# A change to a kernel

A Trainium2 kernel in raw Bass. Each change is traced through the code before it is run; then its result is given, and at the end why.

## The inputs

From the reference program:

~~~python
D_MODEL = 1024
BATCH = 1
SEQ = 256
DEPTH = 1
DEC_BATCH = 8
DEC_SEQ = 1
PAST_LEN = 2048
PAGE_SIZE = 128
MLA_HEADS = 8
Q_LORA = 256
KV_LORA = 128
QK_NOPE = 128
QK_ROPE = 64
V_HEAD = 128
ROPE_THETA = 10000.0
ATTN_SCALE = (QK_NOPE + QK_ROPE) ** -0.5
Q_BLOCK = 128
GLA_HEADS = 4
GLA_DK = 128
GLA_DV = 256
GLA_RANK = 16
GLA_TAU = 16.0
GLA_CHUNK = 64
N_MEM = 256
MEM_HEADS = 4
MEM_HEAD_DIM = 128
N_EXPERTS = 32
TOP_K = 4
D_FF = 1024
SWIGLU_LIMIT = 7.0
SWIGLU_ALPHA = 1.702
EPS = 1e-6
MLA_V_WIDTH = MLA_HEADS * V_HEAD
GLA_K_WIDTH = GLA_HEADS * GLA_DK
GLA_V_WIDTH = GLA_HEADS * GLA_DV
MEM_WIDTH = MEM_HEADS * MEM_HEAD_DIM
IN_SPLITS = (Q_LORA, KV_LORA, QK_ROPE, GLA_K_WIDTH, GLA_K_WIDTH, GLA_V_WIDTH, GLA_V_WIDTH, GLA_RANK, D_MODEL, D_MODEL)
D_IN = Q_LORA + KV_LORA + QK_ROPE + 2 * GLA_K_WIDTH + 2 * GLA_V_WIDTH + GLA_RANK + 2 * D_MODEL
kernel_name = "hybrid_mla_gla_moe_decode_step"
~~~

The reference program's inputs, by name, type and shape:

~~~text
x_prompt: float32 [1, 256, 1024]
x_sample: float32 [8, 1, 1024]
cache_kv_latent: float32 [1, 160, 128, 128]
cache_k_rope: float32 [1, 160, 128, 64]
state_gla: float32 [1, 8, 4, 128, 256]
cache_mem_k: float32 [1, 8, 256, 4, 128]
cache_mem_v: float32 [1, 8, 256, 4, 128]
page_table: int32 [8, 16]
mem_prompt: float32 [1, 256, 1024]
g_attn: float32 [1, 1024]
w_in: float32 [1, 1024, 5584]
g_q: float32 [1, 256]
g_kv: float32 [1, 128]
w_uq: float32 [1, 256, 1536]
w_uk: float32 [1, 128, 8, 128]
w_uv: float32 [1, 128, 8, 128]
w_a2: float32 [1, 16, 512]
b_a: float32 [1, 512]
g_gla: float32 [1, 256]
w_o_mla: float32 [1, 1024, 1024]
w_o_gla: float32 [1, 1024, 1024]
w_out: float32 [1, 1024, 1024]
g_mem: float32 [1, 1024]
w_mk: float32 [1, 1024, 512]
w_mv: float32 [1, 1024, 512]
g_cross: float32 [1, 1024]
w_mq: float32 [1, 1024, 512]
w_mo: float32 [1, 512, 1024]
g_ffn: float32 [1, 1024]
w_router: float32 [1, 1024, 32]
b_router: float32 [1, 32]
w_gate_up: float32 [1, 32, 1024, 2048]
b_gate_up: float32 [1, 32, 2048]
w_down: float32 [1, 32, 1024, 1024]
b_down: float32 [1, 32, 1024]
g_final: float32 [1024]
~~~

## The kernel

This version passes the check below. Parts that the changes do not touch are left out, as marked.

~~~python
from contextlib import ExitStack
import numpy as np
import concourse.bass as bass
from concourse import mybir
ALU = mybir.AluOpType
ACT = mybir.ActivationFunctionType
F32 = mybir.dt.float32
I32 = mybir.dt.int32
U32 = mybir.dt.uint32
AX = mybir.AxisListType.X
P = 128
D = 1024
KC = D // P
PROMPT, SAMPLE = 256, 8
T = PROMPT + SAMPLE
TILES = [(0, 128), (128, 128), (256, 8)]
H_MLA, NOPE, ROPE, LORA = 8, 128, 64, 128
H_GLA, DK, DV, CH = 4, 128, 256, 64
NCH = PROMPT // CH
H_MEM, NMEM = 4, 256
NE, TOPK, DFF = 32, 4, 1024
CAP = 64
MAX_PASS = -(-T // CAP)
PAST, PAGE, NPAGES = 2048, 128, 16
EPS = 1e-6
# ... lines 26 to 30 left out
TRUNK_SLOTS, MOE_SLOTS = 4, 6
C_CQ, C_CKV, C_KR, C_GQ, C_GK, C_GV, C_GG, C_GA, C_ZM, C_ZG = 0, 256, 384, 448, 960, 1472, 2496, 3520, 3536, 4560
GAINS = {"g_attn": 0, "g_mem": 8, "g_cross": 16, "g_ffn": 24, "g_final": 32, "g_q": 40, "g_kv": 42, "g_gla": 43, "b_a": 45}
# ... lines 34 to 78 left out
LIN = (["cq0", "cq1", "ckv", "kr", "rotk"] + [f"mk{h}" for h in range(4)] + ["mv0", "mv1"]
# ... lines 80 to 83 left out
       + ["ga"]
       + [f"la{h}" for h in range(4)] + [f"gg{b}" for b in range(6)] + [f"A{c}" for c in range(4)]
       + [f"kv{n}" for n in range(8)] + ["gg6", "gg7", "spick"]
       + [f"go{n}" for n in range(8)]
       + [f"zm{c}" for c in range(8)] + [f"zg{c}" for c in range(8)]
# ... lines 89 to 95 stand in the diff
TURN = ([f"x{c}" for c in range(8)] + ["gains0", "gains1", "uk0", "uk1"] + [f"m{c}" for c in range(8)]
        + ["mkt0", "mkt1", "ckvt", "krt"]
        + [f"K{n}_{g}" for n in range(12) for g in range(3)] + [f"P0_{c}" for c in range(4)]
        + [f"K{n}_{g}" for n in range(12, 16) for g in range(3)] + [f"P1_{c}" for c in range(4)]
        + [f"pt{u}" for u in range(16)]
        + [f"v{n}" for n in range(10)] + ["ks"] + [f"ko{c}" for c in range(4)]
        + ["xq"] + [f"pt{u}" for u in range(16, 24)]
        + [f"hn{n}" for n in range(6)] + ["cwt"] + [f"y{n}" for n in range(6)])
TI = {n: i for i, n in enumerate(TURN)}
# ... lines 105 to 109 left out
EXPERT_SLOT = (3, 1, 2, 4, 5, 0)
def before_in_slot(n):
    return [i for i in range(n) if RING_SLOT[i] == RING_SLOT[n]]
def build(nc, ins, outs, consts, gains):
    (x_prompt, x_sample, cache_lat, cache_rope, state_gla, mem_k_in, mem_v_in, page_table, mem_prompt, w_in,
     w_uq, w_uk, w_uv, w_a2, w_o_mla, w_o_gla, w_out, w_mk, w_mv, w_mq, w_mo,
     w_router, b_router, w_gate_up, b_gate_up, w_down, b_down) = ins
    (y_prompt, y_sample, o_lat_p, o_rope_p, o_state_p, o_memk_p, o_memv_p, o_lat_s, o_rope_s, o_state_s) = outs
    ctx = ExitStack()
    with ctx:
        sems = {}
        def S(name):
            if name not in sems:
                sems[name] = ctx.enter_context(nc.semaphore("s_" + name))
            return sems[name]
        def sb(name, n, dt=F32, p=P):
            return ctx.enter_context(nc.sbuf_tensor(name, [p, n], dt))
        B = [ctx.enter_context(nc.psum_tensor(f"bank{i}", [P, 512], F32)) for i in range(8)]
# ... lines 128 to 135 left out
        whole = sb("npass", 4, I32)
# ... lines 137 to 139 left out
        ident, ones = con("ident"), con("ones")
        def slot(n):
            return ring[:, n * SLOT:(n + 1) * SLOT]
# ... lines 143 to 145 left out
        X = ring[:, 4 * SLOT:6 * SLOT]
# ... lines 147 to 183 left out
        def turn_bank(name):
            return TURN_BANKS[TI[name] % 2]
        def turn_sem(name):
            return S("turned_by_dve" if TI[name] % 2 == 0 else "turned_by_act")
        def turned(eng, name):
            eng.wait_ge(turn_sem(name), TI[name] // 2 + 1)
        def lin_done(eng, name):
            eng.wait_ge(S("product_out"), LI[name] + 1)
        def lin_full(eng, name):
            eng.wait_ge(S("product_full"), LI[name] + 1)
        def normed_done(eng, k, c=None):
            eng.wait_ge(S("normed"), sum(NORM_CHUNKS[j] for j in range(1, k)) + (NORM_CHUNKS[k] if c is None else c + 1))
        def squares_before(k):
            return sum(KC if j in BY_CHUNK else 1 for j in range(1, k))
        def w_ready(eng, name):
            n = RI[name]
            eng.wait_ge(S(f"slot{RING_SLOT[n]}_loaded"), 16 * (len(before_in_slot(n)) + 1))
# ... lines 201 to 244 left out
        acc = view(17000, 2112, T)
        hn_tok = view(4160, 3072, D)
        mo_ = [7232]
        def moe_buf(n, b=None):
            v = view(mo_[0], n, b)
            mo_[0] += n
            return v
# ... lines 252 to 263 stand in the diff
        curp, curw, cureye = moe_buf(12, 4), moe_buf(6, 2), moe_buf(4)
        logits = moe_buf(96)
# ... lines 266 to 276 stand in the diff
        def _(sp):
            def into(n, nk, cols):
                return slot(n)[:, 0:nk * cols].rearrange("p (c n) -> p c n", c=nk)
            trunk = {"in_a": (w_cols(w_in, 0, 448), 8, 448), "mk": (w_cols(w_mk, 0, 512), 8, 512), "mv": (w_cols(w_mv, 0, 512), 8, 512),
                     "uq": (w_cols(w_uq, 0, 1536), 2, 1536),
# ... lines 282 to 289 left out
            sp.dma_start(C[:, 0:cut], consts[:, 0:cut]).then_inc(S("units_loaded"), 16)
            for tt, (t0, n) in enumerate(TILES):
                src = x_prompt[0, t0:t0 + n, :] if tt < 2 else x_sample[:, 0, :]
                sp.dma_start(x_tok[0:n, tt, :], src).then_inc(S("x_loaded"), 16)
            sp.dma_start(gain_rows[0:N_GAINS, :], gains).then_inc(S("gains_loaded"), 16)
            for n, (name, _) in enumerate(RING):
                if name == "zm0":
                    lin_full(sp, "pv3")
                elif before_in_slot(n):
                    lin_full(sp, RING[before_in_slot(n)[-1]][1])
                src, nk, cols = trunk[name]
                sp.dma_start(into(RING_SLOT[n], nk, cols), src).then_inc(S(f"slot{RING_SLOT[n]}_loaded"), 16)
                if name == "in_a":
# ... lines 303 to 332 stand in the diff
                dst = y_prompt[0, t0:t0 + n, :] if tt < 2 else y_sample[:, 0, :]
                sp.dma_start(dst, y_tok[0:n, tt, :]).then_inc(S("y_stored"), 16)
            sp.wait_ge(S("y_stored"), 48)
        @block.gpsimd
        def _(pool):
# ... lines 338 to 371 left out
            for n in range(4, 16):
                pool.wait_ge(S("turn_full"), TI[f"K{n - 4}_2"] + 1)
                gather_past(n, True)
            for n in range(16):
                if n < 4:
                    pool.wait_ge(S("turn_full"), TI[f"K{n + 12}_2"] + 1)
# ... lines 378 to 394 left out
            pool.wait_ge(S("state_p_out"), 16)
            lin_full(pool, "og7")
            for b in range(8):
                pool.dma_start(Kx[:, b], mem_k_in[0, b].rearrange("(t p) h d -> p t (h d)", p=P)).then_inc(S(f"xkeys{b}"), 16)
            lin_full(pool, "wo7")
# ... lines 400 to 408 stand in the diff
        @block.tensor
        def _(pe):
            order = [0, 0]
            def open_bank(name):
                assert LIN[order[0]] == name, name
# ... lines 414 to 416 left out
            def lin(name, parts, width, m=P):
                open_bank(name)
                for j, (l, r) in enumerate(parts):
                    mm = nc.tensor.matmul(lin_bank(name)[0:m, 0:width], l, r, start=(j == 0), stop=(j == len(parts) - 1))
                mm.then_inc(S("product_full"), 1)
            def turn(name, parts):
# ... lines 423 to 431 left out
                mm.then_inc(S("turn_full"), 1)
# ... lines 433 to 582 left out
            def unit_values(u):
# ... lines 584 to 588 left out
                if u < 16:
                    parts = [(ckv_tok[:, j, :], bufT[u % 2][:, j, :]) for j in range(kw // 128)]
                else:
                    parts = [(memv[:, j, 128 * h:128 * h + 128], bufT[u % 2][:, j, :]) for j in range(kw // 128)]
# ... lines 593 to 747 left out
            nc.tensor.transpose(lin_bank("xmax")[0:32, 0:P], xmxp[:, 0:32], ident).then_inc(S("product_full"), 1)
# ... lines 749 to 786 left out
            for i in range(6):
                tt, g = i // 2, i % 2
                t0, n = TILES[tt]
                turn(f"hn{i}", [(128 * j, n_T[:, 4 * g + j, t0:t0 + n]) for j in range(4)])
            pe.wait_ge(S("routed"), 3)
            for tt, (t0, n) in enumerate(TILES):
# ... lines 793 to 821 stand in the diff
                for c in range(first, last):
                    if c >= 3:
# ... lines 824 to 874 stand in the diff
                norm_chunk(8, c)
            normed_done(pe, 8)
            for i in range(6):
                tt, g = i // 2, i % 2
                t0, n = TILES[tt]
                turn(f"y{i}", [(128 * j, n_T[:, 4 * g + j, t0:t0 + n]) for j in range(4)])
            assert order == [len(LIN), len(TURN)]
        @block.scalar
        def _(act):
            order = [0]
            steps = [0]
            def link(ins):
                steps[0] += 1
                ins.then_inc(S("act_step"), 1)
                act.wait_ge(S("act_step"), steps[0])
            def out(name, dst, func=ACT.Copy, m=P, width=T, src=None, **kw):
                assert LIN[order[0]] == name, name
                order[0] += 1
                lin_full(act, name)
                nc.scalar.activation(dst, lin_bank(name)[0:m, 0:width] if src is None else src, func, **kw).then_inc(S("product_out"), 1)
            def turn_out(name, parts):
                assert TI[name] % 2 == 1, name
                act.wait_ge(S("turn_full"), TI[name] + 1)
                for dst, m, (a, b) in parts:
                    ins = nc.scalar.copy(dst, turn_bank(name)[0:m, a:b])
                ins.then_inc(S("turned_by_act"), 1)
            def root(k, dst):
                act.wait_ge(S("inverse"), k)
                nc.scalar.activation(dst, dst, ACT.Sqrt).then_inc(S("rstd"), 1)
# ... lines 904 to 959 left out
            for q in range(4):
# ... lines 961 to 964 left out
                for c in range(2):
                    act.wait_ge(S("past_scores"), 2 * q + c + 1)
                    a = 1024 * (q % 2) + 512 * c
                    nc.scalar.copy(past[:, q // 2, a:a + 512], SCORE_BANKS[c][:]).then_inc(S("past_copied"), 1)
# ... lines 969 to 995 left out
            for u in range(16):
# ... lines 997 to 999 left out
                for name in AT_UNIT.get(u, []):
# ... lines 1001 to 1003 left out
                    else:
                        out(name, big2[:, :, PROMPT + 4 * i:PROMPT + 4 * i + 4],
                            src=lin_bank(name)[:, 0:32].rearrange("p (j h) -> p h j", j=4))
# ... lines 1007 to 1016 left out
            for n in range(10):
                if TI[f"v{n}"] % 2:
                    c, g = n // 2, n % 2
                    dst, m = (v_tok[:, c, 512 * g:512 * g + 512], CH) if n < 8 else (vs_tok[:, 512 * g:512 * g + 512], 8)
# ... lines 1021 to 1023 left out
            nc.scalar.activation(ge[:, :, PROMPT:T], gla[:, :, PROMPT:T], ACT.Exp, scale=1.0 / 16).then_inc(S("decays"), 1)
            act.wait_ge(S("to_chunk_end"), 4)
            nc.scalar.activation(gtmp[:, :, 0:PROMPT], gtmp[:, :, 0:PROMPT], ACT.Exp, scale=1.0 / 16)
            nc.scalar.activation(gb[:, :, 0:PROMPT], gb[:, :, 0:PROMPT], ACT.Exp, scale=-1.0 / 16).then_inc(S("k_factors"), 1)
# ... lines 1028 to 1032 left out
            nc.scalar.copy(o_smp, SCORE_BANK[:, 0:DV]).then_inc(S("o_sample"), 1)
# ... lines 1034 to 1040 left out
            for n in range(8):
                h, half = n // 2, n % 2
# ... lines 1043 to 1046 left out
            out("spick", gla_out.rearrange("p (h j) t -> p j h t", j=2)[:, :, :, PROMPT:T],
                src=lin_bank("spick")[:, 0:64].rearrange("p (j h b) -> p j h b", j=2, h=H_GLA))
# ... lines 1049 to 1097 left out
            for c in range(KC):
                out(f"mo{c}", big4[:, c, :])
            root(7, rstd2)
            for tt, (_, n) in enumerate(TILES):
                out(f"lg{tt}", logits[0:n, 32 * tt:32 * tt + 32], m=n, width=NE)
            for i in range(6):
# ... lines 1104 to 1110 stand in the diff
                                     accum_out=e4[0:n, 8 * tt + 4:8 * tt + 5]).then_inc(S("top_exp"), 1)
            for tt, (_, n) in enumerate(TILES):
# ... lines 1113 to 1152 stand in the diff
                    tt, g = i // 2, i % 2
                    n = TILES[tt][1]
                    turn_out(f"y{i}", [(y_tok[0:n, tt, 512 * g:512 * g + 512], n, (0, 512))])
            assert order[0] == len(LIN)
        @block.vector
        def _(dve):
            V = nc.vector
            steps = [0]
            def link(ins):
                steps[0] += 1
                ins.then_inc(S("dve_step"), 1)
                dve.wait_ge(S("dve_step"), steps[0])
            def turn_out(name, parts):
                assert TI[name] % 2 == 0, name
                dve.wait_ge(S("turn_full"), TI[name] + 1)
                for dst, m, (a, b) in parts:
                    ins = V.tensor_copy(dst, turn_bank(name)[0:m, a:b])
                ins.then_inc(S("turned_by_dve"), 1)
            def square(src, dst):
                V.tensor_tensor(dst, src, src, ALU.mult).then_inc(S("squares"), 1)
            def square_chunk(src, c, width):
                V.tensor_tensor(squares[:, c * width:(c + 1) * width], src, src, ALU.mult).then_inc(S("squares"), 1)
            def scale_by_rms(k, src, dst, gain, nchunk, width, dim, rs, groups=1):
                dve.wait_ge(S("square_sums"), k)
                for g in range(groups):
                    ins = V.tensor_scalar(rs[:, g, 0:width], B[4 + g][:, 0:width], 1.0 / dim, EPS, ALU.mult, ALU.add)
# ... lines 1179 to 1181 left out
                for c in range(nchunk * groups):
                    r = GAINS[gain] + c % nchunk
                    V.scalar_tensor_tensor(out=dst[:, c, :], in0=src[:, c, :], scalar=gT[:, r:r + 1], in1=rs[:, c // nchunk, 0:width],
                                           op0=ALU.mult, op1=ALU.mult).then_inc(S("normed"), 1)
# ... lines 1186 to 1200 left out
            for i in range(2):
                V.tensor_scalar(idx[:, i, :], SCORE_BANK[:, 0:8], con("within")[:, i:i + 1], 2.0, ALU.add, ALU.mult).then_inc(S("idx"), 1)
# ... lines 1203 to 1217 left out
            V.tensor_tensor(krT[0:64, :], krT[0:64, :], rotk[0:64, :], ALU.add).then_inc(S("k_roped"), 1)
# ... lines 1219 to 1225 left out
            V.tensor_tensor(big3[0:64], big3[0:64], big5[0:64], ALU.add).then_inc(S("q_roped"), 1)
# ... lines 1227 to 1243 left out
            def past_offset(g):
# ... lines 1245 to 1247 left out
                V.tensor_scalar(past_bias[:, g:g + 1], past_bias[:, g:g + 1], ATTN_SCALE, None, ALU.mult).then_inc(S("past_bias"), 1)
# ... lines 1249 to 1256 left out
            def past_out(g):
# ... lines 1258 to 1262 left out
                V.tensor_scalar(o_past[:, g, :], o_past[:, g, :], past_inv[:, g:g + 1], None, ALU.mult).then_inc(S("o_past"), 1)
# ... lines 1264 to 1278 left out
            def unit_scores(u):
# ... lines 1280 to 1292 left out
                V.tensor_reduce(nb[:, v:v + 1], s, AX, ALU.max, negate=True).then_inc(S("shifted"), 1)
            def unit_probs(u):
# ... lines 1295 to 1299 left out
                V.tensor_scalar(s, s, nb[:, 32 + v:33 + v], None, ALU.mult).then_inc(S("probs"), 1)
# ... lines 1301 to 1309 left out
            for n in range(10):
                if TI[f"v{n}"] % 2 == 0:
                    c, g = n // 2, n % 2
                    dst, m = (v_tok[:, c, 512 * g:512 * g + 512], CH) if n < 8 else (vs_tok[:, 512 * g:512 * g + 512], 8)
# ... lines 1314 to 1317 left out
            for b in range(8):
                V.tensor_scalar(k_rows[:, b, :], ks_tok, ident[64:72, 64 + b:65 + b], None, ALU.mult).then_inc(S("k_rows"), 1)
# ... lines 1320 to 1323 left out
            for h in range(4):
                V.tensor_tensor_scan(gb[:, h, 0:PROMPT], con("carry"), gla[:, h, 0:PROMPT], 0.0, ALU.mult, ALU.add).then_inc(S("cumulated"), 1)
# ... lines 1326 to 1332 left out
            V.tensor_tensor(gtmp[:, :, pr], gtmp[:, :, pr], gkT[:, :, pr], ALU.mult).then_inc(S("gla_kout"), 1)
            V.tensor_tensor(gkT[:, :, pr], gkT[:, :, pr], gb[:, :, pr], ALU.mult)
            V.tensor_tensor(gqT[:, :, pr], gqT[:, :, pr], ge[:, :, pr], ALU.mult).then_inc(S("gla_qk"), 1)
            for b in range(8):
# ... lines 1337 to 1340 left out
                for h in range(4):
                    ins = V.scalar_tensor_tensor(out=st[:, h, :], in0=st[:, h, :], scalar=ge[:, h, t:t + 1],
                                                 in1=B[5 + h // 2][:, DV * (h % 2):DV * (h % 2) + DV], op0=ALU.mult, op1=ALU.add)
                ins.then_inc(S("state_new"), 1)
# ... lines 1345 to 1347 left out
            V.tensor_tensor(AT3, AT3, bc(con("upto", CH)[:, None, :], [CH, 16, CH]), ALU.mult).then_inc(S("gla_scores"), 1)
# ... lines 1349 to 1352 left out
            for c in range(1, NCH):
                for h in range(4):
                    ins = V.scalar_tensor_tensor(out=states[:, h, c, :], in0=states[:, h, c - 1, :], scalar=ge[:, h, CH * c + CH - 1:CH * c + CH],
# ... lines 1356 to 1358 left out
            ins.then_inc(S("states_done"), 1)
# ... lines 1360 to 1364 left out
            V.tensor_tensor(gla_out, gla_out, silu_gg, ALU.mult).then_inc(S("gla_gated"), 1)
            lin_done(dve, "om7")
            link(V.tensor_tensor(mla_out, mla_out, sig_zm, ALU.mult))
            for c in range(KC):
                lin_done(dve, f"og{c}")
                link(V.tensor_tensor(big2[:, c, :], big2[:, c, :], sig_zg[:, c, :], ALU.mult))
                V.tensor_tensor(mla_out[:, c, :], mla_out[:, c, :], big2[:, c, :], ALU.add).then_inc(S("merged"), 1)
# ... lines 1372 to 1401 left out
            V.tensor_reduce(xmxp[:, 0:32].rearrange("p (b h) -> p b h", b=8), xs_bh, AX, ALU.max).then_inc(S("x_part_max"), 1)
# ... lines 1403 to 1406 left out
            V.tensor_scalar(xdg[0:32, 0:32], ident[0:32, 0:32], xgm[0:32, 0:1], None, ALU.mult).then_inc(S("x_max_diag"), 1)
# ... lines 1408 to 1413 left out
            V.tensor_reduce(xps[:, 0:32].rearrange("p (b h) -> p b h", b=8), xs_bh, AX, ALU.add).then_inc(S("x_part_sum"), 1)
            unit_scores(23)
            unit_probs(22)
            lin_done(dve, "xsum")
            link(V.reciprocal(xrinv[:, 0:32], xmbc[:, 0:32]))
# ... lines 1419 to 1425 stand in the diff
                            ALU.mult).then_inc(S("xo_sample"), 1)
            add_to_residual(evacuated("mo", big4))
            scale_by_rms(7, h_T, n_T, "g_ffn", KC, T, D, rstd2)
            for tt, (_, n) in enumerate(TILES):
                lin_done(dve, f"lg{tt}")
                lg, t8 = logits[0:n, 32 * tt:32 * tt + 32], top8[0:n, 8 * tt:8 * tt + 8]
                ti, tf = top_i[0:n, 8 * tt:8 * tt + 8], top_f[0:n, 8 * tt:8 * tt + 8]
                link(V.max(t8, lg))
                link(V.max_index(ti, t8, lg))
                V.tensor_copy(tf, ti)
                V.tensor_scalar(e4[0:n, 8 * tt:8 * tt + 4], t8[:, 0:4], t8[:, 0:1], None, ALU.subtract).then_inc(S("top_shifted"), 1)
            for i in range(6):
# ... lines 1438 to 1444 stand in the diff
                               e4[0:n, 8 * tt:8 * tt + 8], con("count", n)[:, 0:NE])
                return ins
            dve.wait_ge(S("top_exp"), 3)
            link(tiles(lambda one, w, tf, e, c32: V.reciprocal(e[:, 5:6], e[:, 4:5])))
            link(tiles(lambda one, w, tf, e, c32: V.tensor_scalar(e[:, 0:4], e[:, 0:4], e[:, 5:6], None, ALU.mult)))
            link(tiles(lambda one, w, tf, e, c32: V.tensor_scalar(w, c32, tf[:, 0:1], e[:, 0:1], ALU.is_equal, ALU.mult)))
            for k in range(1, TOPK):
                link(tiles(lambda one, w, tf, e, c32: V.tensor_scalar(one, c32, tf[:, k:k + 1], e[:, k:k + 1], ALU.is_equal, ALU.mult)))
                link(tiles(lambda one, w, tf, e, c32: V.tensor_tensor(w, w, one, ALU.add)))
# ... lines 1454 to 1460 stand in the diff
            link(ins)
# ... lines 1462 to 1470 stand in the diff
                ins.then_inc(S(done), 1)
            def pick_bias(eye):
# ... lines 1473 to 1482 stand in the diff
            for j in range(2, MAX_PASS):
# ... lines 1484 to 1531 stand in the diff
            scale_by_rms(8, h_T, n_T, "g_final", KC, T, D, rstd2)
            for i in range(6):
                if TI[f"y{i}"] % 2 == 0:
                    tt, g = i // 2, i % 2
                    n = TILES[tt][1]
                    turn_out(f"y{i}", [(y_tok[0:n, tt, 512 * g:512 * g + 512], n, (0, 512))])
# ... lines 1538 to 1542 left out
def kernel(**inputs):
# ... lines 1544 to 1546 left out
    arrays, ins = {}, []
    for name in [n for n in _INS if n not in GAINS]:
        a = np.ascontiguousarray(inputs[name])
        arrays[f"in_{name}"] = a
        ins.append(nc.dram_tensor(f"in_{name}", a.shape, mybir.dt.from_np(a.dtype), kind="ExternalInput").ap())
    rows = np.concatenate([np.ascontiguousarray(inputs[name]).reshape(-1, P) for name in GAINS])
# ... lines 1553 to 1561 left out
~~~

## The check

Each version is built for the chip and then run in the instruction-level simulator with its race detector on. The run must end, and the outputs must be finite and agree with the reference within bounds. A version can fail by a data race, a semaphore race, a deadlock, NaN or inf, wrong values, a read of memory that it has not written, or a refusal by the build. The simulator fills memory that was never written with NaN and refuses most reads of bytes that still belong to an earlier tile.

## Change 1, to the kernel above

~~~diff
--- before.py
+++ after.py
@@ -89,7 +89,7 @@
        + [f"om{c}" for c in range(8)] + [f"og{c}" for c in range(8)] + [f"wo{c}" for c in range(8)]
        + [f"mq{h}" for h in range(4)] + ["xqb0", "xqb1"] + [n for i in range(3) for n in (f"xqb{2 * i + 2}", f"xqb{2 * i + 3}", f"att{16 + i}")]
        + ["att19", "xmax", "att20", "xbc", "att21", "xsum", "att22", "xpv0", "xpv1", "att23", "xpick"]
-       + [f"mo{c}" for c in range(8)] + ["lg0", "lg1", "lg2", "rk0", "rk1", "rk2", "cnt"] + [f"bd{c}" for c in range(8)])
+       + [f"mo{c}" for c in range(8)] + ["lg0", "lg1", "lg2", "rk0", "rk1", "rk2", "cnt"])
 LI = {n: i for i, n in enumerate(LIN)}
 NORM_CHUNKS = {1: KC, 2: KC, 3: 2, 4: 1, 5: KC, 6: KC, 7: KC, 8: KC}
 BY_CHUNK = (1, 2, 6, 7, 8)
@@ -252,12 +252,12 @@
         xg = moe_buf(1024, P)
         gate, up, sg = moe_buf(512), moe_buf(512), moe_buf(512)
         hT = moe_buf(512, P)
-        y_rows = moe_buf(1024)
         sel = moe_buf(3 * 2 * CAP, 2 * CAP)
         wsel = moe_buf(3 * 2 * CAP, 2 * CAP)
         wselT = moe_buf(T)
         pick_b = moe_buf(2 * CAP, CAP)
-        b_gu = moe_buf(2 * DFF)
+        b_gu = moe_buf(DFF // 2)
+        eyes = moe_buf(36)
         posm = moe_buf(3 * 36, 36)
         cw = moe_buf(3 * 36, 36)
         take = moe_buf(3 * 32, 32)
@@ -266,11 +266,13 @@
         top8, e4 = moe_buf(24), moe_buf(24)
         top_i = moe_buf(24).bitcast(U32)
         top_f = moe_buf(24)
-        cwT = moe_buf(T)
-        b_dn = moe_buf(1024)
+        y_rows = moe_buf(1024)
         cnts = moe_buf(40)
         assert mo_[0] <= 17000
         y_tok = view(4160, 3072, D)
+        def hn_rows(tt, g, n):
+            p0 = 32 * g if tt == 2 else 0
+            return hn_tok[p0:p0 + n, tt, :].rearrange("t (k p) -> t k p", k=KC)[:, :, 64 * g:64 * g + 64]
         block = ctx.enter_context(nc.Block())
         w_cols = lambda w, a, n: w[0, :, a:a + n].rearrange("(c p) n -> p c n", p=P)
         @block.sync
@@ -303,30 +305,44 @@
                     sp.dma_start(C[:, cut:], consts[:, cut:]).then_inc(S("const_loaded"), 16)
                     sp.dma_start(wuk, w_uk[0].rearrange("r h n -> r (h n)")).then_inc(S("uk_loaded"), 16)
                     sp.dma_start(m_tok, mem_prompt[0].rearrange("(t p) d -> p t d", p=P)).then_inc(S("mem_loaded"), 16)
-            def expert_weights(e):
-                gu = w_gate_up[0, bass.ds(e, 1)].rearrange("o (c p) n -> p (o c) n", p=P)
-                dn = w_down[0, bass.ds(e, 1)].rearrange("o (c p) n -> p (o c) n", p=P)
-                return [gu[:, 4 * i:4 * i + 4, D * j:D * j + D] for j in range(2) for i in range(2)] + [dn[:, 4 * i:4 * i + 4, :] for i in range(2)]
+            def expert_rows(j):
+                return slot(EXPERT_SLOT[j]).rearrange("p (c n) -> p c n", n=2 * DFF if j < 4 else D)
+            def load_gate_up(e, used):
+                gu = w_gate_up[0, bass.ds(e, 1)].rearrange("o (p c) n -> p (o c) n", p=P)
+                for j in range(4):
+                    if used is not None:
+                        sp.wait_ge(S(f"slot{j}_used"), used)
+                    sp.dma_start(expert_rows(j), gu[:, 2 * j:2 * j + 2, :]).then_inc(S(f"expert_slot{j}"), 16)
+            def load_down(e, used):
+                dn = w_down[0, bass.ds(e, 1)].rearrange("o (h p c) n -> p (o h) c n", p=P, h=2)
+                for j in range(4, MOE_SLOTS):
+                    sp.wait_ge(S(f"slot{j}_used"), used)
+                    sp.dma_start(expert_rows(j), dn[:, j - 4]).then_inc(S(f"expert_slot{j}"), 16)
             last_reader = {RING_SLOT[n]: reader for n, (_, reader) in enumerate(RING)}
-            parts = expert_weights(0)
-            for s in range(MOE_SLOTS):
-                if EXPERT_SLOT[s] < TRUNK_SLOTS:
-                    lin_full(sp, last_reader[EXPERT_SLOT[s]])
+            gu = w_gate_up[0, 0].rearrange("(p c) n -> p c n", p=P)
+            dn = w_down[0, 0].rearrange("(h p c) n -> p h c n", p=P, h=2)
+            for j in range(MOE_SLOTS):
+                if EXPERT_SLOT[j] < TRUNK_SLOTS:
+                    lin_full(sp, last_reader[EXPERT_SLOT[j]])
                 else:
                     lin_full(sp, "xpv1")
-                sp.dma_start(into(EXPERT_SLOT[s], 4, D), parts[s]).then_inc(S(f"expert_slot{s}"), 16)
-            with sp.Fori(1, NE) as e:
-                for s, src in enumerate(expert_weights(e)):
-                    sp.wait_ge(S(f"slot{s}_used"), e)
-                    sp.dma_start(into(EXPERT_SLOT[s], 4, D), src).then_inc(S(f"expert_slot{s}"), 16)
+                sp.dma_start(expert_rows(j), gu[:, 2 * j:2 * j + 2, :] if j < 4 else dn[:, j - 4]).then_inc(S(f"expert_slot{j}"), 16)
+            load_gate_up(1, 1)
+            with sp.Fori(1, NE - 1) as e:
+                load_gate_up(e + 1, e + 1)
+                load_down(e, e)
+            load_down(NE - 1, NE - 1)
             sp.wait_ge(S("npass"), 1)
             npass = sp.value_load(whole[0:1, 0:1], min_val=1, max_val=MAX_PASS)
             with sp.If(npass > 1):
                 with sp.Fori(1, npass) as p:
-                    with sp.Fori(0, NE) as e:
-                        for s, src in enumerate(expert_weights(e)):
-                            sp.wait_ge(S(f"slot{s}_used"), p * NE + e)
-                            sp.dma_start(into(EXPERT_SLOT[s], 4, D), src).then_inc(S(f"expert_slot{s}"), 16)
+                    load_gate_up(0, p * NE)
+                    load_down(0, p * NE)
+                    load_gate_up(1, p * NE + 1)
+                    with sp.Fori(1, NE - 1) as e:
+                        load_gate_up(e + 1, p * NE + e + 1)
+                        load_down(e, p * NE + e)
+                    load_down(NE - 1, p * NE + (NE - 1))
             turned(sp, "y4")
             turned(sp, "y5")
             for tt, (t0, n) in enumerate(TILES):
@@ -400,9 +416,10 @@
             for b in range(8):
                 pool.dma_start(Vx[b], mem_v_in[0, b].rearrange("(t p) h d -> p t (h d)", p=P)).then_inc(S(f"xvalues{b}"), 16)
             lin_full(pool, "xpv1")
-            pool.dma_start(b_dn[0:32, :], b_down[0]).then_inc(S("b_down"), 16)
-            pool.wait_ge(S("bias_cleared"), 1)
-            pool.dma_start(b_gu[0:32, :], b_gate_up[0]).then_inc(S("b_gate_up"), 16)
+            pool.wait_ge(S("rows_cleared"), 1)
+            pool.dma_start(y_rows[0:32, :], b_down[0]).then_inc(S("b_down"), 16)
+            for j in range(4):
+                pool.dma_start(b_gu[32 * j:32 * j + 32, :], b_gate_up[0, :, 512 * j:512 * j + 512]).then_inc(S("b_gate_up"), 16)
             pool.wait_ge(S("stored"), 16 * 7)
             for i in range(4):
                 pool.wait_ge(S(f"state_out{i}"), 32)
@@ -793,29 +810,50 @@
                 lin(f"rk{tt}", [(ones[:, 0:n], take[:, j, :]) for j in range(tt)] + [(con("before")[0:n, 0:n], take[0:n, tt, :])], NE, n)
             lin("cnt", [(ones[0:n, :], take[0:n, tt, :]) for tt, (_, n) in enumerate(TILES)], NE)
             turn("cwt", [(t0, cw[0:n, tt, 0:32]) for tt, (t0, n) in enumerate(TILES)])
-            turned(pe, "cwt")
-            pe.wait_ge(S("b_down"), 16)
-            for c in range(KC):
-                lin(f"bd{c}", [(b_dn[0:32, 128 * c:128 * c + 128], cwT[0:32, :])], T)
-            lin_done(pe, "bd7")
+            lin_done(pe, "cnt")
             def gather():
+                for k in range(4):
+                    for half in range(2):
+                        a = P * (k + 4 * half)
+                        for tt in range(2):
+                            nc.tensor.matmul(B[2 + 3 * half][:, P * k:P * k + P], hn_tok[:, tt, a:a + P], sel[:, tt, :], start=(tt == 0), stop=False)
+                    for half in range(2):
+                        a, rows = P * (k + 4 * half), slice(32 * half, 32 * half + SAMPLE)
+                        mm = nc.tensor.matmul(B[2 + 3 * half][:, P * k:P * k + P], hn_tok[rows, 2, a:a + P], sel[rows, 2, :], start=False, stop=True)
+                mm.then_inc(S("gathered"), 1)
+            def gate_up_rows(first, last, e, n):
+                for k in range(first, last):
+                    j = k // 2
+                    if k % 2 == 0:
+                        pe.wait_ge(S(f"expert_slot{j}"), 16 * n + 16)
+                    for q in range(4):
+                        a = 2 * DFF * (k % 2) + 512 * q
+                        mm = nc.tensor.matmul(B[q // 2][CAP * (q % 2):CAP * (q % 2) + CAP, :], xg[:, k, CAP * e:CAP * e + CAP],
+                                              slot(EXPERT_SLOT[j])[:, a:a + 512], start=False, stop=(k == KC - 1))
+                    if k % 2:
+                        mm.then_inc(S(f"slot{j}_used"), 1)
+            def bias_rows(e):
+                for q in range(4):
+                    nc.tensor.matmul(B[q // 2][CAP * (q % 2):CAP * (q % 2) + CAP, :], pick_b[32 * q:32 * q + 32, e, :], b_gu[32 * q:32 * q + 32, :],
+                                     start=True, stop=False)
+            def turn_hidden(n):
+                pe.wait_ge(S("hidden"), n + 1)
+                for i in range(4):
+                    mm = nc.tensor.transpose(B[3][:, 128 * i:128 * i + 128], up.rearrange("p (a c) -> p c a", c=4)[:, i, :], ident)
+                mm.then_inc(S("hidden_turned"), 1)
+            def down_rows(n):
+                pe.wait_ge(S("hT"), n + 1)
+                pe.wait_ge(S("y_rows"), 2 * n + 4)
                 for k in range(KC):
-                    for tt, (_, n) in enumerate(TILES):
-                        mm = nc.tensor.matmul(B[2 + 3 * (k // 4)][:, P * (k % 4):P * (k % 4) + P], hn_tok[0:n, tt, 128 * k:128 * k + 128],
-                                              sel[0:n, tt, :], start=(tt == 0), stop=(tt == 2))
-                    if k % 4 == 3:
-                        mm.then_inc(S("gathered"), 1)
-            def slot_w(j):
-                return slot(EXPERT_SLOT[j])[:].rearrange("p (c n) -> p c n", c=4)
-            def both_halves(bank, lhs_of, j, first, n):
-                for k in range(KC):
-                    if k % 4 == 0:
-                        pe.wait_ge(S(f"expert_slot{j + k // 4}"), 16 * n + 16)
+                    j, c = 4 + k // 4, k % 4
+                    if c == 0:
+                        pe.wait_ge(S(f"expert_slot{j}"), 16 * n + 16)
                     for half in range(2):
-                        mm = nc.tensor.matmul(bank[CAP * half:CAP * half + CAP, :], lhs_of(k), slot_w(j + k // 4)[:, k % 4, 512 * half:512 * half + 512],
-                                              start=(k == 0 and first), stop=(k == KC - 1))
-                    if k % 4 == 3:
-                        mm.then_inc(S(f"slot{j + k // 4}_used"), 1)
+                        a = D * c + 512 * half
+                        mm = nc.tensor.matmul(B[4][CAP * half:CAP * half + CAP, :], hT[:, c, CAP * (k // 4):CAP * (k // 4) + CAP],
+                                              slot(EXPERT_SLOT[j])[:, a:a + 512], start=(k == 0), stop=(k == KC - 1))
+                    if c == 3:
+                        mm.then_inc(S(f"slot{j}_used"), 1)
             def scatter(m, first, last):
                 pe.wait_ge(S("y_rows"), 4 * m + 4)
                 pe.wait_ge(S("weights_copied"), m + 1)
@@ -824,51 +862,59 @@
                         pe.wait_ge(S("added"), 8 * m + c - 2)
                     nc.tensor.matmul(B[5 + c % 3][:, 0:T], y_rows[:, 128 * c:128 * c + 128], wselT, start=True, stop=True)\
                         .then_inc(S("scattered"), 1)
-            def expert_pair(m, p):
+            def banks_clipped(n):
+                pe.wait_ge(S("gate"), n)
+                pe.wait_ge(S("up_clipped"), n)
+            def expert_pair(m, p, first):
                 pe.wait_ge(S("x_pair"), 2 * m + 2 * p + 2)
                 pe.wait_ge(S("bias_picked"), m + p + 1)
-                for e in range(2):
-                    n = 2 * m + e
-                    for bank in range(2):
-                        if e == 0 and bank == 1:
-                            scatter(m, 0, 5)
-                        for half in range(2):
-                            nc.tensor.matmul(B[bank][CAP * half:CAP * half + CAP, :], pick_b[:, e, :],
-                                             b_gu[:, 1024 * bank + 512 * half:1024 * bank + 512 * half + 512], start=True, stop=False)
-                        both_halves(B[bank], lambda k: xg[:, k, CAP * e:CAP * e + CAP], 2 * bank, False, n)
-                    if e == 0:
-                        scatter(m, 5, KC)
-                        pe.wait_ge(S("weighted"), m + 1)
-                        for tt, (t0, k) in enumerate(TILES):
-                            mm = nc.tensor.transpose(B[2][:, t0:t0 + k], wsel[0:k, tt, :], ident[0:k, 0:k])
-                        mm.then_inc(S("weights_turned"), 1)
-                    else:
-                        pe.wait_ge(S("selected"), m + p + 2)
-                        pe.wait_ge(S("weights_copied"), m + 2)
-                        pe.wait_ge(S("added"), 8 * m + 8)
-                        gather()
-                    pe.wait_ge(S("hidden"), n + 1)
-                    for j in range(4):
-                        mm = nc.tensor.transpose(B[3][:, 128 * j:128 * j + 128], up[:, 128 * j:128 * j + 128], ident)
-                    mm.then_inc(S("hidden_turned"), 1)
-                    pe.wait_ge(S("hT"), n + 1)
-                    pe.wait_ge(S("y_rows"), 2 * n + 4)
-                    both_halves(B[4], lambda k: hT[:, k % 4, CAP * (k // 4):CAP * (k // 4) + CAP], 4, True, n)
+                n = 2 * m
+                if not (first and isinstance(m, int)):
+                    banks_clipped(n)
+                bias_rows(0)
+                gate_up_rows(0, 4, 0, n)
+                if not first:
+                    turn_hidden(n - 1)
+                gate_up_rows(4, KC, 0, n)
+                if not first:
+                    down_rows(n - 1)
+                banks_clipped(n + 1)
+                bias_rows(1)
+                gate_up_rows(0, 4, 1, n + 1)
+                turn_hidden(n)
+                scatter(m, 0, 5)
+                gate_up_rows(4, KC, 1, n + 1)
+                scatter(m, 5, KC)
+                pe.wait_ge(S("selected"), m + p + 2)
+                pe.wait_ge(S("added"), 8 * m + 8)
+                gather()
+                pe.wait_ge(S("weighted"), m + 1)
+                for tt, (t0, k) in enumerate(TILES):
+                    mm = nc.tensor.transpose(B[6][:, t0:t0 + k], wsel[0:k, tt, :], ident[0:k, 0:k])
+                mm.then_inc(S("weights_turned"), 1)
+                down_rows(n)
             turned(pe, "hn4")
             turned(pe, "hn5")
-            pe.wait_ge(S("b_gate_up"), 16)
+            pe.wait_ge(S("b_gate_up"), 64)
+            pe.wait_ge(S("b_down"), 16)
             pe.wait_ge(S("selected"), 1)
             gather()
-            with pe.Fori(0, NE // 2) as q:
-                expert_pair(q, 0)
+            expert_pair(0, 0, True)
+            with pe.Fori(1, NE // 2) as q:
+                expert_pair(q, 0, False)
+            turn_hidden(NE - 1)
+            down_rows(NE - 1)
             npass = pe.value_load(whole[0:1, 0:1], min_val=1, max_val=MAX_PASS)
             with pe.If(npass > 1):
                 with pe.Fori(1, npass) as p:
                     pe.wait_ge(S("selected"), p * (NE // 2 + 1) + 1)
                     pe.wait_ge(S("x_pair"), 2 * p * (NE // 2 + 1))
                     gather()
-                    with pe.Fori(0, NE // 2) as q:
-                        expert_pair(p * (NE // 2) + q, p)
+                    expert_pair(p * (NE // 2), p, True)
+                    with pe.Fori(1, NE // 2) as q:
+                        expert_pair(p * (NE // 2) + q, p, False)
+                    turn_hidden(p * NE + (NE - 1))
+                    down_rows(p * NE + (NE - 1))
             pe.wait_ge(S("added"), npass * (8 * NE // 2))
             scatter(npass * (NE // 2), 0, KC)
             for c in range(KC):
@@ -1104,7 +1150,8 @@
                 if TI[f"hn{i}"] % 2:
                     tt, g = i // 2, i % 2
                     n = TILES[tt][1]
-                    turn_out(f"hn{i}", [(hn_tok[0:n, tt, 512 * g:512 * g + 512], n, (0, 512))])
+                    act.wait_ge(S("turn_full"), TI[f"hn{i}"] + 1)
+                    nc.scalar.copy(hn_rows(tt, g, n), turn_bank(f"hn{i}")[0:n, :].rearrange("t (p k) -> t k p", k=KC)).then_inc(S("turned_by_act"), 1)
             for tt, (_, n) in enumerate(TILES):
                 act.wait_ge(S("top_shifted"), tt + 1)
                 nc.scalar.activation(e4[0:n, 8 * tt:8 * tt + 4], e4[0:n, 8 * tt:8 * tt + 4], ACT.Exp,
@@ -1113,40 +1160,51 @@
                 out(f"rk{tt}", posm[0:n, tt, 0:NE], m=n, width=NE)
             out("cnt", cnts[:, 0:NE], width=NE)
             if TI["cwt"] % 2:
-                turn_out("cwt", [(cwT[0:NE, :], NE, (0, T))])
-            for c in range(KC):
-                out(f"bd{c}", acc[:, c, :])
+                turn_out("cwt", [(wselT[0:NE, :], NE, (0, T))])
             def gathered(g):
+                act.wait_ge(S("gathered"), g + 1)
                 for half in range(2):
-                    act.wait_ge(S("gathered"), 2 * g + half + 1)
                     nc.scalar.copy(xg[:, 4 * half:4 * half + 4, :].rearrange("p a b -> p (a b)"), B[2 + 3 * half][:]).then_inc(S("x_pair"), 1)
-            def expert_pair(m, p):
-                for e in range(2):
-                    n = 2 * m + e
-                    act.wait_ge(S("gate"), n + 1)
-                    nc.scalar.activation(sg, gate, ACT.Sigmoid, scale=1.702).then_inc(S("sigmoid"), 1)
-                    if e == 0:
-                        act.wait_ge(S("weights_turned"), m + 1)
-                        nc.scalar.copy(wselT, B[2][:, 0:T]).then_inc(S("weights_copied"), 1)
-                    else:
-                        act.wait_ge(S("slot3_used"), n + 1)
-                        gathered(m + p + 1)
-                    act.wait_ge(S("hidden_turned"), n + 1)
-                    nc.scalar.copy(hT.rearrange("p a b -> p (a b)"), B[3][:]).then_inc(S("hT"), 1)
-                    act.wait_ge(S("slot5_used"), n + 1)
-                    for half in range(2):
-                        nc.scalar.copy(y_rows[CAP * e:CAP * e + CAP, 512 * half:512 * half + 512], B[4][CAP * half:CAP * half + CAP, :])\
-                            .then_inc(S("y_rows"), 1)
+            def hidden_out(n):
+                act.wait_ge(S("hidden_turned"), n + 1)
+                nc.scalar.copy(hT.rearrange("p a b -> p (a b)"), B[3][:]).then_inc(S("hT"), 1)
+            def sigmoid(n):
+                act.wait_ge(S("gate"), n + 1)
+                nc.scalar.activation(sg, gate, ACT.Sigmoid, scale=1.702).then_inc(S("sigmoid"), 1)
+            def down_out(n, e):
+                act.wait_ge(S("slot5_used"), n + 1)
+                for half in range(2):
+                    nc.scalar.copy(y_rows[CAP * e:CAP * e + CAP, 512 * half:512 * half + 512], B[4][CAP * half:CAP * half + CAP, :])\
+                        .then_inc(S("y_rows"), 1)
+            def expert_pair(m, p, first):
+                n = 2 * m
+                if not first:
+                    hidden_out(n - 1)
+                sigmoid(n)
+                if not first:
+                    down_out(n - 1, 1)
+                hidden_out(n)
+                sigmoid(n + 1)
+                gathered(m + p + 1)
+                act.wait_ge(S("weights_turned"), m + 1)
+                nc.scalar.copy(wselT, B[6][:, 0:T]).then_inc(S("weights_copied"), 1)
+                down_out(n, 0)
             gathered(0)
-            with act.Fori(0, NE // 2) as q:
-                expert_pair(q, 0)
+            expert_pair(0, 0, True)
+            with act.Fori(1, NE // 2) as q:
+                expert_pair(q, 0, False)
+            hidden_out(NE - 1)
+            down_out(NE - 1, 1)
             act.wait_ge(S("npass"), 1)
             npass = act.value_load(whole[0:1, 0:1], min_val=1, max_val=MAX_PASS)
             with act.If(npass > 1):
                 with act.Fori(1, npass) as p:
                     gathered(p * (NE // 2 + 1))
-                    with act.Fori(0, NE // 2) as q:
-                        expert_pair(p * (NE // 2) + q, p)
+                    expert_pair(p * (NE // 2), p, True)
+                    with act.Fori(1, NE // 2) as q:
+                        expert_pair(p * (NE // 2) + q, p, False)
+                    hidden_out(p * NE + (NE - 1))
+                    down_out(p * NE + (NE - 1), 1)
             root(8, rstd2)
             for i in range(6):
                 if TI[f"y{i}"] % 2:
@@ -1419,7 +1477,10 @@
             unit_probs(23)
             V.memset(posm, FAR)
             V.memset(cw, 0.0)
-            V.memset(b_gu, 0.0).then_inc(S("bias_cleared"), 1)
+            V.memset(eyes, 0.0)
+            V.memset(acc, 0.0)
+            V.memset(wselT, 0.0)
+            V.memset(y_rows, 0.0).then_inc(S("rows_cleared"), 1)
             link(V.memset(take, 0.0))
             lin_done(dve, "xpick")
             V.tensor_tensor(xo[:, :, PROMPT:T], xps[:, 0:32].rearrange("p (b h) -> p h b", b=8), xrinv[:, 0:32].rearrange("p (b h) -> p h b", b=8),
@@ -1438,7 +1499,9 @@
                 if TI[f"hn{i}"] % 2 == 0:
                     tt, g = i // 2, i % 2
                     n = TILES[tt][1]
-                    turn_out(f"hn{i}", [(hn_tok[0:n, tt, 512 * g:512 * g + 512], n, (0, 512))])
+                    dve.wait_ge(S("turn_full"), TI[f"hn{i}"] + 1)
+                    V.tensor_copy(hn_rows(tt, g, n), turn_bank(f"hn{i}")[0:n, :].rearrange("t (p k) -> t k p", k=KC)).then_inc(S("turned_by_dve"), 1)
+            link(V.tensor_reduce(eyes[:, 0:NE], ident.rearrange("p (j e) -> p e j", j=4), AX, ALU.add))
             def tiles(step):
                 for tt, (_, n) in enumerate(TILES):
                     ins = step(logits[0:n, 32 * tt:32 * tt + 32], cw[0:n, tt, 0:NE], top_f[0:n, 8 * tt:8 * tt + 8],
@@ -1454,7 +1517,7 @@
             for tt, (_, n) in enumerate(TILES):
                 V.tensor_scalar(take[0:n, tt, :], cw[0:n, tt, 0:NE], 0.0, None, ALU.is_gt).then_inc(S("routed"), 1)
             if TI["cwt"] % 2 == 0:
-                turn_out("cwt", [(cwT[0:NE, :], NE, (0, T))])
+                turn_out("cwt", [(wselT[0:NE, :], NE, (0, T))])
             lin_done(dve, "rk2")
             for tt, (_, n) in enumerate(TILES):
                 ins = V.tensor_scalar(logits[0:n, 32 * tt:32 * tt + 32], take[0:n, tt, :], -FAR, FAR, ALU.mult, ALU.add)
@@ -1462,9 +1525,11 @@
             for tt, (_, n) in enumerate(TILES):
                 ins = V.tensor_tensor(posm[0:n, tt, 0:NE], posm[0:n, tt, 0:NE], logits[0:n, 32 * tt:32 * tt + 32], ALU.add)
             link(ins)
+            link(V.tensor_copy(posm[32:32 + SAMPLE, 2, 0:NE], posm[0:SAMPLE, 2, 0:NE]))
             def one_hots(dst, ranks, weights, done):
                 for e in range(2):
                     for tt, (_, n) in enumerate(TILES):
+                        n = 32 + SAMPLE if weights is None and tt == 2 else n
                         ins = V.tensor_scalar(dst[0:n, tt, CAP * e:CAP * e + CAP], con("count", n), ranks[0:n, tt, e:e + 1],
                                               None if weights is None else weights[0:n, tt, e:e + 1], ALU.is_equal,
                                               ALU.bypass if weights is None else ALU.mult)
@@ -1473,10 +1538,10 @@
                 V.tensor_copy(pick_b, bc(eye.rearrange("p (e o) -> p e o", o=1), [P, 2, CAP])).then_inc(S("bias_picked"), 1)
             def start_pass():
                 one_hots(sel, posm[:, :, 0:2], None, "selected")
-                pick_bias(ident[:, 0:2])
+                pick_bias(eyes[:, 0:2])
             start_pass()
-            V.memset(y_rows, 0.0).then_inc(S("y_rows"), 4)
-            V.memset(wselT, 0.0).then_inc(S("weights_copied"), 1)
+            turned(dve, "cwt")
+            V.tensor_copy(whole[0:1, 1:2], whole[0:1, 2:3]).then_inc(S("y_rows"), 4)
             lin_done(dve, "cnt")
             link(V.tensor_reduce(cnts[0:1, 32:33], cnts[0:1, 0:NE], AX, ALU.max))
             link(V.tensor_scalar(cnts[0:1, 33:34], cnts[0:1, 32:33], float(CAP), 1.0, ALU.is_gt, ALU.add))
@@ -1484,48 +1549,49 @@
                 link(V.scalar_tensor_tensor(out=cnts[0:1, 32 + j:33 + j], in0=cnts[0:1, 32:33], scalar=float(CAP * j), in1=cnts[0:1, 31 + j:32 + j],
                                             op0=ALU.is_gt, op1=ALU.add))
             V.tensor_copy(whole[0:1, 0:1], cnts[0:1, 31 + MAX_PASS:32 + MAX_PASS]).then_inc(S("npass"), 1)
-            lin_done(dve, "bd7")
             def add_scattered(m, first, last):
                 for c in range(first, last):
                     dve.wait_ge(S("scattered"), 8 * m + c + 1)
                     V.tensor_tensor(acc[:, c, :], acc[:, c, :], B[5 + c % 3][:, 0:T], ALU.add).then_inc(S("added"), 1)
-            def expert_pair(q, m, p):
+            def hidden(n):
+                dve.wait_ge(S("slot3_used"), n + 1)
+                V.tensor_scalar(gate, B[0][:], 7.0, None, ALU.min).then_inc(S("gate"), 1)
+                V.tensor_scalar(up, B[1][:], 7.0, -7.0, ALU.min, ALU.max).then_inc(S("up_clipped"), 1)
+                dve.wait_ge(S("gate"), n + 1)
+                dve.wait_ge(S("up_clipped"), n + 1)
+                V.scalar_tensor_tensor(out=up, in0=up, scalar=1.0, in1=gate, op0=ALU.add, op1=ALU.mult).then_inc(S("gated_up"), 1)
+                dve.wait_ge(S("gated_up"), n + 1)
+                dve.wait_ge(S("sigmoid"), n + 1)
+                V.tensor_tensor(up, up, sg, ALU.mult).then_inc(S("hidden"), 1)
+            def expert_pair(q, m, p, first):
                 dve.wait_ge(S("bias_picked"), m + p + 1)
+                if not (first and isinstance(m, int)):
+                    dve.wait_ge(S("weights_turned"), m)
                 V.tensor_copy(curp, posm[:, :, bass.ds(2 * q, 4)])
                 V.tensor_copy(curw, cw[:, :, bass.ds(2 * q, 2)])
-                V.tensor_copy(cureye, ident[:, bass.ds(2 * q, 4)]).then_inc(S("pair_columns"), 1)
+                V.tensor_copy(cureye, eyes[:, bass.ds(2 * q, 4)]).then_inc(S("pair_columns"), 1)
                 dve.wait_ge(S("pair_columns"), m + 1)
                 one_hots(wsel, curp, curw, "weighted")
-                dve.wait_ge(S("gathered"), 2 * m + 2 * p + 2)
+                dve.wait_ge(S("gathered"), m + p + 1)
                 one_hots(sel, curp[:, :, 2:4], None, "selected")
-                for e in range(2):
-                    n = 2 * m + e
-                    dve.wait_ge(S("slot1_used"), n + 1)
-                    V.tensor_scalar(gate, B[0][:], 7.0, None, ALU.min).then_inc(S("gate"), 1)
-                    if e == 0:
-                        add_scattered(m, 0, 5)
-                    dve.wait_ge(S("slot3_used"), n + 1)
-                    V.tensor_scalar(up, B[1][:], 7.0, -7.0, ALU.min, ALU.max).then_inc(S("up_clipped"), 1)
-                    dve.wait_ge(S("up_clipped"), n + 1)
-                    V.scalar_tensor_tensor(out=up, in0=up, scalar=1.0, in1=gate, op0=ALU.add, op1=ALU.mult).then_inc(S("gated_up"), 1)
-                    dve.wait_ge(S("gated_up"), n + 1)
-                    dve.wait_ge(S("sigmoid"), n + 1)
-                    V.tensor_tensor(up, up, sg, ALU.mult).then_inc(S("hidden"), 1)
-                    if e == 0:
-                        add_scattered(m, 5, KC)
+                hidden(2 * m)
+                add_scattered(m, 0, KC)
+                hidden(2 * m + 1)
                 pick_bias(cureye[:, 2:4])
-            with dve.Fori(0, NE // 2) as q:
-                expert_pair(q, q, 0)
+            expert_pair(0, 0, 0, True)
+            with dve.Fori(1, NE // 2) as q:
+                expert_pair(q, q, 0, False)
             dve.wait_ge(S("npass"), 1)
             npass = dve.value_load(whole[0:1, 0:1], min_val=1, max_val=MAX_PASS)
             with dve.If(npass > 1):
                 with dve.Fori(1, npass) as p:
                     V.tensor_scalar(posm, posm, float(-CAP), None, ALU.add).then_inc(S("next_ranks"), 1)
                     dve.wait_ge(S("next_ranks"), p)
-                    dve.wait_ge(S("gathered"), 2 * p * (NE // 2 + 1))
+                    dve.wait_ge(S("gathered"), p * (NE // 2 + 1))
                     start_pass()
-                    with dve.Fori(0, NE // 2) as q:
-                        expert_pair(q, p * (NE // 2) + q, p)
+                    expert_pair(0, p * (NE // 2), p, True)
+                    with dve.Fori(1, NE // 2) as q:
+                        expert_pair(q, p * (NE // 2) + q, p, False)
             add_scattered(npass * (NE // 2), 0, KC)
             dve.wait_ge(S("added"), (npass * (NE // 2) + 1) * 8)
             add_to_residual(lambda c: acc[:, c, :])
~~~

### Trace

1. The hunks, in order.
- `LIN` loses `bd0..bd7`.
- The buffer hunk shrinks `b_gu` to 512 columns, adds `eyes`, drops `cwT` and `b_dn`, moves `y_rows` to the tail, and adds `hn_rows`.
- SP loads experts with rows split `(p c)` and prefetches gate/up, using `expert_slot{j}` and `slot{j}_used`.
- Pool loads `b_down` into `y_rows[0:32]` and `b_gate_up` into four 32-row blocks, after `rows_cleared`.
- PE has a new `gather` (B[2], B[5]), `gate_up_rows` and `bias_rows` (B[0], B[1]), `turn_hidden` (B[3]), `down_rows` (B[4]), a peeled first pair, and weight transposes in B[6].
- ScalarE has a new hn copy, has `wselT` in its `cwt` branch, drops the `bd` copies, and reorders the pair.
- VectorE memsets `eyes`, `acc`, `wselT` and `y_rows`, reduces `eyes`, copies `posm` to partitions 32..39, replaces two starting memsets by one copy on `whole`, and uses `hidden(n)`.

2. `LIN` and its users. `bd` is removed from the list, from the PE, from ScalarE's `out` calls and from VectorE's `lin_done(dve, "bd7")`. The PE now has `lin_done(pe, "cnt")`, and the two `order` asserts still balance.

3. SP weight counts. Expert 0 is loaded with no `used` wait beyond the trunk. `load_gate_up(1, 1)` waits `slot0_used..slot3_used >= 1`. In the loop e=1 loads gate/up of 2 at used 2 and down of 1 at used 1; e=30 loads gate/up of 31 and down of 30; then down of 31 follows at used 31. Pass p starts at p*32 and follows the same line. The PE waits `16 * n + 16`, matching the n+1st load. It issues `gate_up_rows` for 2m+1 before `down_rows(2m)`, and SP issues gate/up of e+1 before down of e. No cycle arises between SP and PE.

4. Weight layout. With `"o (p c) n -> p (o c) n"`, slot j < 4 holds chunks c = 2j, 2j+1, so partition p and chunk k hold feature 8p+k. The transposed `xg[:, k, :]` must then hold feature 8p+k on partition p. `hn_rows` views the source bank as `"t (p k) -> t k p"`: column 8p'+k of half g is feature 512g+8p'+k, stored at k*128 + 64g + p'. For tiles 0 and 1 that gives feature 8p+k at column k*128+p, as needed.

5. Do the sample rows in tile 2 keep that? `p0 = 32 * g if tt == 2 else 0` puts g=0 on partitions 0..7, columns p 0..63 of every chunk k, and g=1 on partitions 32..39, columns p 64..127 of every chunk. The new gather reads `a, rows = P * (k + 4 * half), slice(32 * half, 32 * half + SAMPLE)` and `hn_tok[rows, 2, a:a + P]`. For half 0, k=0 it reads partitions 0..7, columns 0..127. Columns 64..127 there were not written by any printed copy; the g=1 values for chunk 0 sit on partitions 32..39. For half 1, chunk 4, it reads partitions 32..39, whose columns 0..63 of that chunk are not written. The split by g is along p, while the gather splits along chunk. Half of every sample token's features therefore comes from whatever the region at `view(4160, 3072, D)` held before. What that was stands in left-out lines. If finite, sample outputs are wrong; if never written, the read itself is at fault.

6. `posm` and `sel` for the doubled rows. `link(V.tensor_copy(posm[32:32 + SAMPLE, 2, 0:NE], posm[0:SAMPLE, 2, 0:NE]))` fills partitions 32..39, and `one_hots` runs to n=40 for tile 2. Rows 8..31 hold `FAR` from the memset. Both matmul operands start at partition 32 for half 1, so the selection side is consistent.

7. Gate/up bias. `eyes` column e sums `ident` columns j*32+e, so it is 1 on partitions e, 32+e, 64+e, 96+e. `pick_b[32q:32q+32]` then selects b row e of block q, and `b_gu` block q holds columns 512q. Bank B[q//2], half q%2, gets that block. The final pair reads `eyes` columns 30..33, inside 36. The bias matmul opens each half with `start=True`, and the halves lie in different quadrants. The PE waits `b_gate_up` at 64 for four DMAs. This closes.

8. `down_rows` layout. `up` columns 4a+c are transposed for chunk c, giving hidden 4a+c on partition a. Half h of the slots holds rows 512h+4p+c. The 128 rows of `up` are half*64+token, so `hT[:, c, CAP*(k//4)...]` meets slot 4+k//4. The two agree.

9. The down bias now rides on scatter 0: `y_rows[0:32]` holds `b_down`, the rest is zero, and `wselT[0:32]` holds `cwt`. The PE waits `b_down >= 16`. VectorE waits `turned(dve, "cwt")` and then increments `y_rows` by 4. `acc` is cleared early. Which semaphores does scatter 0 need? `pe.wait_ge(S("y_rows"), 4 * m + 4)` gives 4, which is met. `pe.wait_ge(S("weights_copied"), m + 1)` gives 1.

10. Who raises `weights_copied` to 1? The removed line was `V.memset(wselT, 0.0).then_inc(S("weights_copied"), 1)`. The new early `V.memset(wselT, 0.0)` has no increment, the `cwt` copy increments only `turned_by_*`, and the `whole` copy increments only `y_rows`. The sole printed increment left is ScalarE's `nc.scalar.copy(wselT, B[6][:, 0:T]).then_inc(S("weights_copied"), 1)`.

11. Follow pair 0. The PE passes `bias_rows(0)`, gate/up of expert 0, `banks_clipped(1)`, `bias_rows(1)`, `gate_up_rows(0, 4, 1, 1)` and `turn_hidden(0)`, then stops in `scatter(0, 0, 5)` at `weights_copied >= 1` with the value 0. ScalarE does `sigmoid(0)` and `hidden_out(0)`, then `sigmoid(1)` waits `gate >= 2`. VectorE finishes `hidden(0)` and enters `add_scattered(0, 0, KC)`, waiting `scattered >= 1`, which the stopped PE must give. Even past that, ScalarE's `wselT` copy waits `weights_turned >= 1`, which the PE raises after both scatters. The cycle closes on every schedule.

12. Do the old counts leave a spare increment? Formerly the memset gave 1 and each pair 1, and the old gather waited `m + 2` after copy m: exactly 1+(m+1). The closing `scatter(npass * (NE // 2), 0, KC)` needs 16*npass+1, while the copies now supply 16*npass. The missing one is confirmed from both ends, by the printed lines.

13. The dummy copy `V.tensor_copy(whole[0:1, 1:2], whole[0:1, 2:3])` reads column 2 of the `npass` tile. Its writer, if any, is not printed. It is an int32 read, so no float NaN would follow from the fill pattern as such; a refusal is possible but not shown.

14. Remaining places. ScalarE's `down_out(n - 1, 1)` overwrites `y_rows[64:128]` only after `slot5_used`, which the PE raises after the previous scatter. B[6] takes the weight transposes only after `added >= 8m+8`, so VectorE's reads of that bank are done. VectorE's `weights_turned >= m` guards the overwrite of `wsel`.

15. Weighing. The missing `weights_copied` increment stops the PE in the first pair on every schedule, before any result leaves. The sample-row mismatch of step 5 would give wrong values, and sooner a refusal only if those bytes were never written, which rests on unseen lines; the `whole` read is likewise open. The forecast is a hang in the first expert pair, the PE waiting on `weights_copied`, VectorE on `scattered` and ScalarE on `gate`.

Verdict before the run: it deadlocks (chance of passing: 3 in 100).

### Result

The version read memory that it had not written, or went out of bounds.

~~~text
RuntimeError: Attempt to read data for sbuf tensor npass (id: 12) accessed memory that's uninitialized
~~~

## Trying a fix

The message names `npass`, the tile `whole`. The change's `V.tensor_copy(whole[0:1, 1:2], whole[0:1, 2:3])` reads column 2, whose only printed accesses are this read; columns 0 and 1 are the ones written. Step 13 left that open. The copy exists to carry `y_rows` += 4 after the `cwt` wait, so it needs a written source, and `eyes[0:1, 0:1]` is one. The lost `weights_copied` increment of steps 10 to 12 must be restored beside it, or `scatter(0, 0, 5)` never starts. Step 5's mismatch holds too: `gather` wants chunks 0 to 3 of the samples on partitions 0 to 7 and chunks 4 to 7 on 32 to 39, so each sample copy has to split by chunk, not by `g`. That keeps the new `gather` and its separate banks.

~~~diff
--- before.py
+++ after.py
@@ -272,6 +272,8 @@
         y_tok = view(4160, 3072, D)
         def hn_rows(tt, g, n):
-            p0 = 32 * g if tt == 2 else 0
-            return hn_tok[p0:p0 + n, tt, :].rearrange("t (k p) -> t k p", k=KC)[:, :, 64 * g:64 * g + 64]
+            src = turn_bank(f"hn{2 * tt + g}")[0:n, :].rearrange("t (p k) -> t k p", k=KC)
+            parts = [(0, 0, 4), (32, 4, KC)] if tt == 2 else [(0, 0, KC)]
+            return [(hn_tok[p0:p0 + n, tt, :].rearrange("t (k p) -> t k p", k=KC)[:, a:b, 64 * g:64 * g + 64], src[:, a:b, :])
+                    for p0, a, b in parts]
         block = ctx.enter_context(nc.Block())
         w_cols = lambda w, a, n: w[0, :, a:a + n].rearrange("(c p) n -> p c n", p=P)
@@ -1152,5 +1154,7 @@
                     n = TILES[tt][1]
                     act.wait_ge(S("turn_full"), TI[f"hn{i}"] + 1)
-                    nc.scalar.copy(hn_rows(tt, g, n), turn_bank(f"hn{i}")[0:n, :].rearrange("t (p k) -> t k p", k=KC)).then_inc(S("turned_by_act"), 1)
+                    for dst, src in hn_rows(tt, g, n):
+                        ins = nc.scalar.copy(dst, src)
+                    ins.then_inc(S("turned_by_act"), 1)
             for tt, (_, n) in enumerate(TILES):
                 act.wait_ge(S("top_shifted"), tt + 1)
@@ -1501,5 +1505,7 @@
                     n = TILES[tt][1]
                     dve.wait_ge(S("turn_full"), TI[f"hn{i}"] + 1)
-                    V.tensor_copy(hn_rows(tt, g, n), turn_bank(f"hn{i}")[0:n, :].rearrange("t (p k) -> t k p", k=KC)).then_inc(S("turned_by_dve"), 1)
+                    for dst, src in hn_rows(tt, g, n):
+                        ins = V.tensor_copy(dst, src)
+                    ins.then_inc(S("turned_by_dve"), 1)
             link(V.tensor_reduce(eyes[:, 0:NE], ident.rearrange("p (j e) -> p e j", j=4), AX, ALU.add))
             def tiles(step):
@@ -1542,5 +1548,6 @@
             start_pass()
             turned(dve, "cwt")
-            V.tensor_copy(whole[0:1, 1:2], whole[0:1, 2:3]).then_inc(S("y_rows"), 4)
+            V.tensor_copy(whole[0:1, 1:2], eyes[0:1, 0:1]).then_inc(S("y_rows"), 4)
+            V.tensor_copy(whole[0:1, 2:3], eyes[0:1, 0:1]).then_inc(S("weights_copied"), 1)
             lin_done(dve, "cnt")
             link(V.tensor_reduce(cnts[0:1, 32:33], cnts[0:1, 0:NE], AX, ALU.max))
~~~

The two carrier copies read a written, linked value, and columns 1 and 2 of `whole` have no printed reader. `weights_copied` then gives 16*npass+1, as the last scatter needs. Each sample copy fills its `g` half of all eight chunks, so `gather` reads written rows. `turned_by_act` and `turned_by_dve` keep their counts, the increment riding on the second copy as in `turn_out`. The remaining risk is the early memsets of `acc` and `wselT`, whose bytes may have earlier users in left-out lines. Chance of passing: 77 in 100.

The patched version passed the check.

The run confirms that the refused read is gone and that the check meets no further fault; the patched version was not run on a chip. The patch cures the fault: the carrier copy reads a written value and the missing increment is back. It keeps the row-split `gather` and gives up no printed part of the change, at the price of one more carrier copy and of splitting each of the two sample copies in two. The `weights_copied` and sample-row hunks were not run alone, so neither is proven by itself.

## Why change 1 failed

The rule is the check's own: a copy's read of SBUF memory that the program has not written is refused, whatever the dtype and whether or not the value is used. Before the change the two starting increments rode on `V.memset(y_rows, 0.0)` and `V.memset(wselT, 0.0)`, which read nothing.

The order of events explains why the refusal came before the hang. VectorE meets the carrier copy right after `start_pass()` and `turned(dve, "cwt")`. The PE can only stop at `weights_copied` after `bias_rows(1)`, which needs `banks_clipped(1)`, that is VectorE's `hidden(0)`, issued after the copy.

On a chip this read alone would harm nothing: it moves an unused int32 into unused column 1. The same version would still hang a chip, because `weights_copied` never reaches 1.

The trace in hindsight. Step 13 found the very line and then dropped it: "Its writer, if any, is not printed", "a refusal is possible but not shown". It turned on NaN, though the check refuses such an unwritten read by a copy whatever the dtype. The printed evidence was enough to rank it: apart from the copy's own write to column 1, the printed lines write only `whole[0:1, 0:1]`, and `value_load` reads only that column.

Step 15 then put the hang first without placing the copy in VectorE's order. Step 11 itself shows VectorE finishing `hidden(0)` before the PE stops, so the copy had already run. Its "before any result leaves" is also too wide: Pool passes `pool.wait_ge(S("state_p_out"), 16)` before it issues the `b_gate_up` loads that the PE needs, so by its name the prompt state's store is done before the first pair. What lies behind the hang is the store of `y_prompt` and `y_sample`.

Step 4 says that `hn_rows` views the source bank; it is the destination view, and the `"t (p k) -> t k p"` view of the bank stands in the copy lines. The layout it derives is right. Steps 10 to 12 hold by the printed counts, though the hang itself was not run. Step 5's sample-row mismatch also stands, and was not run alone either. The patched version has neither fault.

To carry over. When a change adds a dummy copy to carry a semaphore increment, find the writer of the exact columns it reads. When several faults are found, place each in its engine's issue order before ranking them.
